# A change to a kernel

A Trainium2 kernel in raw Bass. Each change is traced through the code before it is run; then its result is given, and at the end why.

## The inputs

From the reference program:

~~~python
D_MODEL = 1024
BATCH = 1
SEQ = 256
DEPTH = 2
N_A_LAYERS = DEPTH // 2
N_B_LAYERS = DEPTH - N_A_LAYERS
DIFF_HEADS = 8
DIFF_SUB_DIM = D_MODEL // (2 * DIFF_HEADS)
DIFF_V_DIM = 2 * DIFF_SUB_DIM
SWA_Q_HEADS = 16
SWA_KV_HEADS = 2
SWA_HEAD_DIM = D_MODEL // SWA_Q_HEADS
SWA_GROUP = SWA_Q_HEADS // SWA_KV_HEADS
SWA_KV_WIDTH = SWA_KV_HEADS * SWA_HEAD_DIM
WINDOW = 128
BLOCK = 128
D_FF = 2816
ROPE_THETA = 500000.0
ROT_DIM = SWA_HEAD_DIM // 4
NORM_EPS = 1e-5
kernel_name = "yoco_diffattn_swa_sink_macaron"
_drawn_inputs = setup_inputs
def setup_inputs(seed: int = 0) -> dict:
    key = jax.random.key(seed)
    ks = iter(jax.random.split(key, 40))
    f32 = jnp.float32
    def dense(shape, fan_in):
        return jax.random.normal(next(ks), shape, f32) * (fan_in ** -0.5)
    def gain(shape):
        return 1.0 + 0.02 * jax.random.normal(next(ks), shape, f32)
    def small(shape, s):
        return s * jax.random.normal(next(ks), shape, f32)
    x = jax.random.normal(next(ks), (BATCH, SEQ, D_MODEL), f32)
    offsets = jax.random.randint(next(ks), (BATCH, 1), 0, 4096, dtype=jnp.int32)
    positions = jnp.arange(SEQ, dtype=jnp.int32)[None, :] + offsets
    return {
        "x": x,
        "positions": positions,
        "ln_ffn1": gain((DEPTH, D_MODEL)),
        "ffn1_w_gate": dense((DEPTH, D_MODEL, D_FF), D_MODEL),
        "ffn1_w_up": dense((DEPTH, D_MODEL, D_FF), D_MODEL),
        "ffn1_w_down": dense((DEPTH, D_FF, D_MODEL), D_FF),
        "ln_mix": gain((DEPTH, D_MODEL)),
        "ln_ffn2": gain((DEPTH, D_MODEL)),
        "ffn2_w_gate": dense((DEPTH, D_MODEL, D_FF), D_MODEL),
        "ffn2_w_up": dense((DEPTH, D_MODEL, D_FF), D_MODEL),
        "ffn2_w_down": dense((DEPTH, D_FF, D_MODEL), D_FF),
        "a_w_qkv": dense((N_A_LAYERS, D_MODEL, 3 * D_MODEL), D_MODEL),
        "a_w_o": dense((N_A_LAYERS, D_MODEL, D_MODEL), D_MODEL),
        "a_lambda_q1": small((N_A_LAYERS, DIFF_SUB_DIM), 0.1),
        "a_lambda_k1": small((N_A_LAYERS, DIFF_SUB_DIM), 0.1),
        "a_lambda_q2": small((N_A_LAYERS, DIFF_SUB_DIM), 0.1),
        "a_lambda_k2": small((N_A_LAYERS, DIFF_SUB_DIM), 0.1),
        "a_subln": gain((N_A_LAYERS, DIFF_V_DIM)),
        "b_w_q": dense((N_B_LAYERS, D_MODEL, D_MODEL), D_MODEL),
        "b_b_q": small((N_B_LAYERS, D_MODEL), 0.02),
        "b_sinks": small((N_B_LAYERS, SWA_Q_HEADS), 0.5),
        "b_w_o": dense((N_B_LAYERS, D_MODEL, D_MODEL), D_MODEL),
        "b_b_o": small((N_B_LAYERS, D_MODEL), 0.02),
        "kv_norm": gain((D_MODEL,)),
        "kv_w_k": dense((D_MODEL, SWA_KV_WIDTH), D_MODEL),
        "kv_b_k": small((SWA_KV_WIDTH,), 0.02),
        "kv_w_v": dense((D_MODEL, SWA_KV_WIDTH), D_MODEL),
        "kv_b_v": small((SWA_KV_WIDTH,), 0.02),
        "final_norm": gain((D_MODEL,)),
    }
def setup_inputs(seed=0):
    import zlib
    import numpy as np
    out = dict(_drawn_inputs(seed))
    spreads = {}
    factors = {'ln_ffn1': 4.238,
     'ln_ffn2': 6.343,
     'a_subln': 4.293,
     'b_b_q': 8.0,
     'b_sinks': 28.689,
     'b_b_o': 31.84,
     'kv_norm': 8.0,
     'kv_b_k': 59.708,
     'kv_b_v': 35.688,
     'final_norm': 7.506}
    for name, (base, spread) in spreads.items():
        noise = np.random.default_rng([zlib.crc32(name.encode()), seed]).standard_normal(out[name].shape)
        drawn = base * np.exp(spread * noise) if base else spread * noise
        out[name] = __import__('jax').numpy.asarray(drawn.astype(out[name].dtype))
    for name, factor in factors.items():
        out[name] = (out[name] * factor).astype(out[name].dtype)
    return out
~~~

## The kernel

This version passes the check below. Parts that the changes do not touch are left out, as marked.

~~~python
import math
from contextlib import ExitStack
import numpy as np
import concourse.bass as bass
from concourse import mybir
F32 = mybir.dt.float32
F32R = mybir.dt.float32r
BF16 = mybir.dt.bfloat16
I32 = mybir.dt.int32
ALU = mybir.AluOpType
ACT = mybir.ActivationFunctionType
AX = mybir.AxisListType
P = 128
D = 1024
SEQ = 256
FF = 2816
KT = D // P
NPOS = SEQ // P
BANK = 512
UNIT = 2048
UNITS_HELD = 4
CH = 256
N_CHUNK = FF // CH
FT = FF // P
# ... lines 25 to 27 left out
H_BLOCKS = N_CHUNK // 2
# ... lines 29 to 42 left out
U_KV = U_FFN2_0 + FFN_UNITS
U_FFN1_1 = U_KV + 1
U_WQ = U_FFN1_1 + FFN_UNITS
# ... lines 46 to 53 stand in the diff
VEC_RING = 3
class Tally:
    def __init__(self):
        self.n = {}
        self.turn = None
# ... lines 59 to 62 left out
    def last(self, key):
        n = self.n.get(key, 0)
        if self.turn is not None and key in self.per_turn:
# ... lines 66 to 68 left out
        self.turn, self.per_turn, self.before = turn, per_turn, dict(self.n)
# ... lines 70 to 74 left out
        self.turn = None
# ... lines 76 to 79 left out
        part = math.floor(rest / 2.0 ** e) * 2.0 ** e
# ... lines 81 to 83 left out
def trunk(nc, a, out):
    with ExitStack() as ctx:
        def sb(name, shape, dt=F32):
            return ctx.enter_context(nc.sbuf_tensor(name, shape, dt))
        def sem(name):
            return ctx.enter_context(nc.semaphore(name))
# ... lines 90 to 99 stand in the diff
        with nc.sbuf_tensor("att_2", [P, FT * SEQ], F32) as att_2:
            pass
# ... lines 102 to 113 stand in the diff
        gains = sb("gains", [P, 6 * KT])
        sinks = sb("sinks", [P, 2 * HEADS])
        negsink = sb("negsink", [P, 2 * HEADS])
# ... lines 117 to 122 left out
        ang = sb("ang", [P, NPOS, ROT // 2])
        turns = sb("turns", [P, NPOS, ROT // 2])
        whole = sb("whole", [P, NPOS, ROT // 2])
# ... lines 126 to 131 stand in the diff
        mask_b = sb("mask_b", [P, 2, P], BF16)
        ss = sb("ss", [P, NPOS])
        ss_part = sb("ss_part", [P, 2])
# ... lines 135 to 139 left out
        rden = sb("rden", [P, NPOS, HEADS, 2])
        sink_e = sb("sink_e", [P, NPOS, HEADS, 2])
        coef = sb("coef", [P, NPOS, HEADS])
# ... lines 143 to 150 stand in the diff
        a_mix = shared[:, 0:1024].rearrange("p (r n) -> p r n", r=2)
        lams = shared[:, 512:512 + 4 * HD].rearrange("p (i d) -> p i d", i=4)
        lamp = shared[:, 512 + 4 * HD:512 + 6 * HD].rearrange("p (i d) -> p i d", i=2)
        q_a = att_1[:, 0:2 * D].rearrange("p (t n) -> p t n", t=NPOS)
        k_a = att_1[:, 2 * D:4 * D].rearrange("p (t n) -> p t n", t=NPOS)
        v_a = att_2[:, 0:2 * D].rearrange("p (t n) -> p t n", t=NPOS)
# ... lines 157 to 164 stand in the diff
        landed = [xn[:, pos, 0:BANK] for pos in range(NPOS)]
        x_turned = [[silu[:, pos, :, :].rearrange("p j n -> p (j n)"), h[:, pos, :]] for pos in range(NPOS)]
# ... lines 167 to 170 left out
        last_turned = [h[:, pos, CH:2 * CH] for pos in range(NPOS)]
        last_bounce = nc.dram_tensor("h_last_bounce", (NPOS, P, CH), F32).ap()
        last_landed = [xn[:, pos, BANK:BANK + CH] for pos in range(NPOS)]
        qT = att_2[:, 2 * D:4 * D].rearrange("p (k s) -> p k s", k=HEADS)
        k_wide = [f[:, 4 * D:5 * D] for f in (att_1, att_2)]
        pT = att_1[:, 0:2 * D].rearrange("p (r n) -> p r n", r=2)
        kv_xn = h[:, :, :].rearrange("p a n -> p (a n)")
        probs = [silu[:, :, :, :].rearrange("p a b n -> p (a b n)"),
# ... lines 179 to 206 left out
        s_bounced = [sem(f"s_bounced{i}") for i in range(NPOS)]
# ... lines 208 to 210 left out
        s_last_bounced = [sem(f"s_last_bounced{i}") for i in range(NPOS)]
# ... lines 212 to 229 left out
        s_h_sums = sem("s_h_sums")
        s_h_sums_hi = sem("s_h_sums_hi")
# ... lines 232 to 234 left out
        s_t_hi = sem("s_t_hi")
        s_t_lo = sem("s_t_lo")
        s_t_used = sem("s_t_used")
# ... lines 238 to 241 left out
        s_pool = sem("s_pool")
# ... lines 243 to 253 left out
        s_kdup = sem("s_kdup")
# ... lines 255 to 263 left out
        def own(pos):
            return slice(P * pos, P * (pos + 1))
# ... lines 266 to 280 left out
        NORMS = ["ln_ffn1_0", "ln_mix_0", "ln_ffn2_0", "kv_norm", "ln_ffn1_1", "ln_mix_1", "ln_ffn2_1",
                 "final_norm"]
        RAW = ["ln_mix_0", "ln_ffn2_0", "kv_norm", "ln_ffn1_1", "ln_mix_1", "ln_ffn2_1"]
# ... lines 284 to 292 left out
        def gain_of(name, j):
            at = KT * RAW.index(name) + 4 * j
            return gains[:, at:at + 4]
        def hi_count(name, pos, kt):
            if pos == 0:
                return KT * FIRST_MOVES.index(name) + kt + 1
            at = KT * RAW.index(name) + kt + 1
            if name in ("kv_norm", "ln_ffn1_1"):
                at = KT * RAW.index("kv_norm") + KT * (kt // 4) + 4 * (name == "kv_norm") + kt % 4 + 1
            return at
        def gain_column(name, kt):
            at = KT * RAW.index(name) + kt
# ... lines 305 to 312 left out
        def rstd_count(name, pos):
            at = NORMS.index("kv_norm" if name == "ln_ffn1_1" else name)
# ... lines 315 to 341 left out
        def seven_no(f, n):
            return N_SEVEN * f + n + 1
        def raw_tile(u, k, j):
            return raw[:, slot(u), D * k + BANK * j:D * k + BANK * (j + 1)]
        def block_no(f, g):
            return H_BLOCKS * f + g + 1
# ... lines 348 to 358 left out
        def tile_of(view, kt):
            return view[:, kt // 4, BANK * (kt % 4):BANK * (kt % 4 + 1)]
# ... lines 361 to 366 left out
        def _(pe):
            uses = [0] * 8
            count = [0]
            def take(b, turn=None):
                if turn is not None:
                    pe.wait_ge(s_read[b], turn + uses[b])
                elif uses[b]:
# ... lines 374 to 381 left out
            def unit_ready(u, turn=None):
                pe.wait_ge(s_lo, u + 1 if turn is None else turn * UNITS_HELD + (u + 1))
            def columns_pass(u, half, pos, j, key, turn=None, part=None, name=None):
                in_halves = pos == 0 and turn is None and u in HALVED
                if in_halves:
                    pe.wait_ge(s_unit_half, HALVED.index(u) + 1)
                elif pos == 0:
# ... lines 389 to 392 left out
                ks = range(4) if part is None else (2 * part, 2 * part + 1)
# ... lines 394 to 397 left out
                for k, i in terms:
# ... lines 399 to 403 left out
                    cols = slice(BANK * k, BANK * (k + 1))
                    xs, ws = ((xT_hi, w_hi), (xT_hi, w_lo), (xT_lo, w_hi))[i]
                    mm = nc.tensor.matmul(bank[b][:, :], xs[:, kt, own(pos)], ws[:, slot(u), cols],
                                          start=(kt == 0 and i == 0), stop=(kt == KT - 1 and i == 2))
# ... lines 408 to 411 left out
                elif half == 1:
# ... lines 413 to 415 left out
            def last_rows_pass(u, kt0, key):
                for j in range(2):
                    for k in range(2):
                        kt = kt0 + k
                        cols = slice(D * k + BANK * j, D * k + BANK * (j + 1))
# ... lines 421 to 427 left out
            def rows_pass(u, kt0, n_kt, pos, lhs_hi, lhs_lo, key, part=None, lo_ready=None, first=None):
                if first is None:
# ... lines 430 to 432 left out
                elif pos == 0:
# ... lines 434 to 437 left out
                for k in range(2) if part is None else (part,):
                    kt = kt0 + k
                    for j in range(2):
                        cols = slice(D * k + BANK * j, D * k + BANK * (j + 1))
# ... lines 442 to 447 left out
                    for j in range(2):
                        cols = slice(D * k + BANK * j, D * k + BANK * (j + 1))
# ... lines 450 to 455 left out
                elif kt == n_kt - 1:
# ... lines 457 to 465 left out
            def seven(f, u, n):
                def a_tile(pos, k):
# ... lines 468 to 480 stand in the diff
                pe.wait_ge(s_t_lo, seven_no(f, n))
                for b in (4, 5, 6, 7) if begin else ():
# ... lines 483 to 485 left out
                three(acc(1, 0), a_tile(1, 1), t_tile(T4)).then_inc(s_t_used, 1)
# ... lines 487 to 499 left out
            def tiles(view, j):
                return [view[:, BANK * j + P * i:BANK * j + P * (i + 1)] for i in range(4)]
# ... lines 502 to 512 left out
            def ffn(f, u0, name, next_name):
# ... lines 514 to 516 left out
                def first_tile(kt, pos):
# ... lines 518 to 527 left out
                    for i, (xs, ws) in enumerate(((xT_hi, w_hi), (xT_hi, w_lo), (xT_lo, w_hi))):
                        mm = nc.tensor.matmul(bank[b][:, :], xs[:, kt, own(pos)], tile_of(ws, kt),
                                              start=(kt == 0 and i == 0), stop=(kt == KT - 1 and i == 2))
                    if pos == 1 and k == 3:
                        mm.then_inc(s_used, 1)
                    if pos == 0 and kt == KT - 1:
                        fill(mm, ("gu", f, 0, 0))
                    if kt == KT - 1:
# ... lines 536 to 571 left out
                at = count[0], list(uses)
                with pe.Fori(0, LOOP_TURNS) as turn:
                    turn_of(1, turn)
                assert count[0] - at[0] == FILLED_PER_TURN
                count[0] += FILLED_PER_TURN * (LOOP_TURNS - 1)
                for b in range(8):
                    uses[b] += (uses[b] - at[1][b]) * (LOOP_TURNS - 1)
                turn_of(4)
                gate_up(20, 1, 0, 5)
                def down(ts, pos):
                    for i in ts:
                        if (pos, i) == (1, 2 * H_BLOCKS - 2):
                            pe.wait_ge(s_hT_lo[1], block_no(f, H_BLOCKS - 1))
                        if i == DN_UNITS - 1:
                            pe.wait_ge(s_last_lo[pos], f + 1)
                        rows_pass(u0 + GU_UNITS + i, 2 * DN_ORDER[i], FT, pos, hT_hi, hT_lo, ("down", f),
                                  first=(i == 0))
                pe.wait_ge(s_hT_lo[0], block_no(f, H_BLOCKS - 1))
                down((0, 1), 0)
                pe.wait_ge(s_hT_lo[1], block_no(f, H_BLOCKS - 2))
                down((0, 1), 1)
                for i in range(2, SEVEN_END):
                    if i in SEVEN:
                        seven(f, u0 + GU_UNITS + i, SEVEN.index(i))
# ... lines 596 to 600 left out
                if next_name:
                    if f == 0:
                        pe.wait_ge(s_gain_rows, 16 * len(RAW))
                        take(6)
                        fill(nc.tensor.transpose(bank[6][:, 0:6 * KT], gain_rows, ident[0:6 * KT, 0:6 * KT]), ("gains",))
# ... lines 606 to 650 left out
            def p_transposes(layer, pos, r):
# ... lines 652 to 656 left out
                view = probs[r % 2].rearrange("p (i c k q) -> p i c k q", i=n, c=2, k=nk)
# ... lines 658 to 679 left out
            def turned_values(pos, r):
# ... lines 681 to 687 left out
                for i in range(0, n, 2):
                    at = P * (first_head + i)
# ... lines 690 to 822 left out
            for pos in range(NPOS):
                for i in range(4):
                    if pos == 0 and i == 2:
                        pe.wait_ge(s_kdup, 2)
# ... lines 827 to 850 left out
        def _(sp):
            def load(u, parts, turn=None):
                if u >= UNITS_HELD:
                    n = u - UNITS_HELD + 1
                    sp.wait_ge(s_lo, n if turn is None else turn * UNITS_HELD + n)
                for i, (dst, src) in enumerate(parts):
                    sp.dma_start(dst, src).then_inc(s_raw[slot(u)], 16)
            def h_out(f, pos, g):
                sp.wait_ge(s_turned[pos], block_no(f, g))
                sp.dma_start(bounce[pos], turned[pos]).then_inc(s_bounced[pos], 16)
            def h_in(f, pos, g):
                sp.wait_ge(s_bounced[pos], block_no(f, g) * 16)
# ... lines 863 to 866 left out
            def h_last_out(f, pos):
                sp.wait_ge(s_last_turned[pos], f + 1)
                sp.dma_start(last_bounce[pos], last_turned[pos]).then_inc(s_last_bounced[pos], 16)
            def h_last_in(f, pos):
                sp.wait_ge(s_last_bounced[pos], (f + 1) * 16)
# ... lines 872 to 891 left out
            def ffn(f, u0, name, w_gate, w_up, w_down, l, *vectors):
# ... lines 893 to 898 left out
                for i, (kt0, kt1) in enumerate(FIRST_PARTS) if f == 0 else ():
                    dst = raw[:, kt0 // 4, BANK * (kt0 % 4):BANK * (kt0 % 4 + kt1 - kt0)].rearrange(
                        "p (k g c) -> p k g c", k=kt1 - kt0, g=2)
                    for g, w in enumerate((gate, up)):
                        if g == 0 or i >= 2:
                            sp.dma_start(dst[:, :, g, :], w[:, kt0:kt1, 0:CH]).then_inc(first_full(i), 16)
# ... lines 905 to 915 left out
                def down(*ts):
                    view = w_down[l].rearrange("(k p) n -> p k n", p=P)
                    for i in ts:
                        u = u0 + GU_UNITS + i
                        dst = raw[:, slot(u), :].rearrange("p (k n) -> p k n", k=2)
                        if i - UNITS_HELD in SEVEN:
                            sp.wait_ge(s_t_sums, seven_no(f, SEVEN.index(i - UNITS_HELD)))
# ... lines 923 to 966 left out
            def rows(u0, n, w):
                view = w.rearrange("(k p) n -> p k n", p=P)
# ... lines 969 to 982 left out
            def columns(u0, n_chunks, w, name):
                view = w.rearrange("(k p) n -> p k n", p=P)
# ... lines 985 to 994 left out
            def vector(name, u0):
                src = {"b_b_q": a["b_b_q"][0:1], "b_b_o": a["b_b_o"][0:1], "final_norm": a["final_norm"].unsqueeze(0)}[name]
                n = VECS.index(name)
                sp.wait_ge(s_used, u0 + GU_UNITS + SEVEN[n] + 1)
                sp.dma_start(vec[:, n, :], src.to_broadcast([P, D])).then_inc(s_vec[n], 16)
# ... lines 1000 to 1019 left out
            sp.dma_start(out[0, own(1), BANK:D], xn[:, 1, BANK:D]).then_inc(s_out, 16)
            sp.wait_ge(s_out, 16 * 3)
        @block.gpsimd
        def _(pool):
# ... lines 1024 to 1061 left out
            for i, name in enumerate(RAW):
                src = {"ln_mix_0": a["ln_mix"][0], "ln_ffn2_0": a["ln_ffn2"][0], "kv_norm": a["kv_norm"],
                       "ln_ffn1_1": a["ln_ffn1"][1], "ln_mix_1": a["ln_mix"][1], "ln_ffn2_1": a["ln_ffn2"][1]}[name]
                pool.dma_start(gain_rows[KT * i:KT * (i + 1), :],
# ... lines 1066 to 1101 left out
            def rope(view, n, pos):
# ... lines 1103 to 1107 left out
                nc.gpsimd.tensor_tensor(straight, view[:, :, 0:ROT], c, ALU.mult).then_inc(s_pool, 1)
                t.next("pool")
                for i in range(2):
                    nc.gpsimd.tensor_tensor(crossed[:, :, half * i:half * (i + 1)],
                                            view[:, :, half * (1 - i):half * (2 - i)],
# ... lines 1113 to 1116 left out
                return nc.gpsimd.tensor_tensor(view[:, :, 0:ROT], straight, crossed, ALU.add)
# ... lines 1118 to 1120 left out
            for which, view in enumerate((q_a, k_a)):
                for pos in range(NPOS):
                    for j in range(2):
                        in_sbuf(pool, ("qkv", which, j, pos))
                        cols = slice(BANK * j, BANK * (j + 1))
                        rope(view[:, pos, cols].rearrange("p (g d) -> p g d", d=HD), HEADS, pos).then_inc(s_rope, 1)
                        t.next("rope")
            def sub_norm_scale(pos, j):
                heads = slice(4 * j, 4 * j + 4)
# ... lines 1130 to 1141 left out
            for pos in range(NPOS):
# ... lines 1143 to 1147 left out
                ins.then_inc(s_kdup, 1)
            norm_scale(0)
            norm_scale(1)
            for pos in range(NPOS):
                for j in range(2):
                    in_sbuf(pool, ("q_b", j, pos))
                    cols = slice(BANK * j, BANK * (j + 1))
# ... lines 1155 to 1162 left out
        def _(act):
            act.dma_start(first_rows, a["ln_ffn1"][0, :].rearrange("(k p) -> k p", p=P)).then_inc(s_first_rows, 16)
            first_up = a["ffn1_w_up"][0].rearrange("(k p) f -> p k f", p=P)
            for kt in range(2):
                act.dma_start(tile_of(raw, kt)[:, CH:2 * CH], first_up[:, kt, 0:CH]).then_inc(first_full(kt), 16)
            def split(u, turn=None):
                if u >= N_UNITS:
                    return
                grow = 0 if turn is None else turn
                act.wait_ge(s_raw[slot(u)], grow * 32 + 32 * (u // UNITS_HELD + 1))
                if u >= UNITS_HELD:
                    n = u - UNITS_HELD + 1
                    act.wait_ge(s_used, n if turn is None else turn * UNITS_HELD + n)
                nc.scalar.activation(w_parts(u)[0], raw[:, slot(u), :], ACT.Copy).then_inc(s_hi, 1)
            def split_with_t1(u, f, n):
                act.wait_ge(s_t1, seven_no(f, n))
# ... lines 1179 to 1189 stand in the diff
                    if t.last(key):
                        act.wait_ge(done, t.last(key))
            def square(pos, key=None):
                if key is None:
# ... lines 1194 to 1201 left out
            def x_hi(name, key=None):
                for j in range(2):
# ... lines 1204 to 1207 left out
                    nc.scalar.activation(x_parts(name)[0][:, 4 * j:4 * j + 4, own(0)],
                                         y_of(name, j).rearrange("p (t s) -> p t s", t=4),
                                         ACT.Copy).then_inc(s_y_hi, 1)
            def landed_hi(name, pos, j):
                act.wait_ge(s_x_landed[pos][j], 16 * H_READS * (move_no(name, pos) + 1))
                for kt in range(4 * j, 4 * j + 4):
                    nc.scalar.activation(squares(x_parts(name)[0], pos, kt), landed_tile(pos, kt), ACT.Copy,
                                         scale=gain_column(name, kt)).then_inc(s_land_hi[pos], 1)
            def ffn(f, u0, name, aside=None):
                def silu_gate(pos, j, g, turn=None):
                    if pos == 0:
                        n = filled["gu", f, g, j]
                        act.wait_ge(s_filled, n if turn is None else turn * FILLED_PER_TURN + n)
                    else:
                        n = u0 + 4 * g + 2 * j + 2
                        act.wait_ge(s_used, n if turn is None else turn * UNITS_HELD + n)
                    nc.scalar.activation(silu_of(pos, j, g), bank[acc(pos, j)][:, 0:CH], ACT.Silu,
                                         scale=rstd[:, pos:pos + 1]).then_inc(s_silu, 1)
                def h_hi(pos, g, turn=0):
                    act.wait_ge(s_hT[pos], (block_no(f, g) + turn) * 16 * H_READS)
                    nc.scalar.activation(hT_hi[:, bass.ds((g + turn) * 4, 4), own(pos)].rearrange("p t (q s) -> p t q s", q=4),
                                         landed[pos].rearrange("p (q t s) -> p t q s", q=4, t=4),
                                         ACT.Copy).then_inc(s_hipart, 1)
                def h_last_hi(pos):
                    act.wait_ge(s_last_hT[pos], (f + 1) * 16 * H_READS)
                    nc.scalar.activation(hT_hi[:, FT - 2:FT, own(pos)].rearrange("p t (q s) -> p t q s", q=4),
                                         last_landed[pos].rearrange("p (q t s) -> p t q s", q=4, t=2),
                                         ACT.Copy).then_inc(s_hipart, 1)
                def turn_of(g, turn=None):
# ... lines 1237 to 1247 left out
                    if g:
                        h_hi(1, g - 1, 0 if turn is None else turn)
# ... lines 1250 to 1252 left out
                    split(u0 + 4 * g + 6, turn)
                    split(u0 + 4 * g + 7, turn)
# ... lines 1255 to 1262 stand in the diff
                    silu_gate(1, 0, 0)
                    split(4)
# ... lines 1265 to 1277 left out
                with act.Fori(0, LOOP_TURNS) as turn:
                    turn_of(1, turn)
# ... lines 1280 to 1297 stand in the diff
                if aside:
                    aside()
# ... lines 1300 to 1310 left out
            def copy_bank(dst, b, sem_full, n, scale=1.0):
                act.wait_ge(sem_full, n)
                return nc.scalar.activation(dst, bank[b][:, :], ACT.Copy, scale=scale)
            def transposed(dst, b, key):
                copy_bank(dst, b, s_filled, filled[key]).then_inc(s_read[b], 1)
            def scaled(pos, r):
# ... lines 1317 to 1320 left out
                for c in range(2):
                    for i in range(n):
                        ins = nc.scalar.activation(p[:, i, c, :], p[:, i, c, :], ACT.Copy,
                                                   scale=rden[:, pos, n * r + i, c:c + 1])
                    ins.then_inc(s_scaled, 1)
            def exps(layer, pos, r, cs=(0, 1)):
                sinks_of = slice(per_bank(pos) * r, per_bank(pos) * (r + 1))
# ... lines 1328 to 1344 left out
            def p_transposed(layer, pos, r):
                for c in (1,) if layer == 0 else (0, 1):
                    at = 0 if layer == 0 else BANK * c
                    transposed(pT[:, r % 2, at:at + BANK], pair(r)[c], ("pT", layer, pos, r, c))
            def first_split(kt):
                part = [kt0 <= kt < kt1 for kt0, kt1 in FIRST_PARTS].index(True)
                act.wait_ge(first_full(part), 32)
                nc.scalar.activation(tile_of(w_hi, kt), tile_of(raw, kt), ACT.Copy
                                     ).then_inc(s_hi if kt % 4 == 3 else s_part_hi, 1)
            def first_hi(pos, j):
                in_sbuf(act, ("xT", "ln_ffn1_0", pos, j))
                nc.scalar.activation(xT_hi[:, 4 * j:4 * j + 4, own(pos)],
                                     xn[:, pos, BANK * j:BANK * (j + 1)].rearrange("p (k s) -> p k s", k=4),
                                     ACT.Copy).then_inc(s_hipart, 1)
# ... lines 1359 to 1398 left out
            projection(0, 0, 1, q_a[:, 0, BANK:D])
# ... lines 1400 to 1404 left out
            projection(0, 1, 1, q_a[:, 1, BANK:D])
            projection(1, 0, 0, k_a[:, 0, 0:BANK])
            projection(1, 0, 1, k_a[:, 0, BANK:D])
# ... lines 1408 to 1414 left out
            projection(1, 1, 1, k_a[:, 1, BANK:D])
# ... lines 1416 to 1418 left out
            projection(2, 0, 1, v_a[:, 0, BANK:D])
# ... lines 1420 to 1434 left out
            def o_hi(layer, pos, j):
                act.wait_ge(s_filled, filled["oT", layer, pos, j])
                src = bank[o_bank(layer, pos, j)][:, :].rearrange("p (k s) -> p k s", k=4)
                nc.scalar.activation(xT_hi[:, 4 * j:4 * j + 4, own(pos)], src, ACT.Copy).then_inc(s_o_hi, 1)
# ... lines 1439 to 1462 left out
            projection(2, 1, 1, v_a[:, 1, BANK:D])
# ... lines 1464 to 1519 left out
            for j in range(2):
                cols = slice(BANK * j, BANK * (j + 1))
# ... lines 1522 to 1526 left out
            nc.scalar.activation(xn[:, 1, 0:BANK], xn[:, 1, 0:BANK], ACT.Copy, scale=rstd[:, 1:2]).then_inc(s_last, 1)
# ... lines 1528 to 1530 left out
        def _(dve):
# ... lines 1532 to 1535 left out
            def split(u, turn=None):
                if u >= N_UNITS:
                    return
                dve.wait_ge(s_hi, u + 1 if turn is None else turn * UNITS_HELD + (u + 1))
                hi, lo = w_parts(u)
                nc.vector.tensor_tensor(lo, raw[:, slot(u), :], hi.bitcast(F32), ALU.subtract).then_inc(s_lo, 1)
            def t_first(f, u, n):
                dve.wait_ge(s_raw[slot(u)], 32 * (u // UNITS_HELD + 1))
                nc.vector.tensor_tensor(raw_tile(u, 0, 1), raw_tile(u, 0, 1), raw_tile(u, 0, 0),
                                        ALU.add).then_inc(s_t1, 1)
# ... lines 1546 to 1568 stand in the diff
                nc.vector.tensor_tensor(s_raw_tile(3), a_tile(1, 0), a_tile(0, 0), ALU.subtract)
                nc.vector.tensor_tensor(s_raw_tile(4), a_tile(0, 1), s_raw_tile(2),
                                        ALU.subtract).then_inc(s_h_sums, 1)
            def a_copied(pos):
                nc.vector.tensor_copy(a_copy[pos].rearrange("p (t q s) -> p t q s", t=2, q=4),
# ... lines 1574 to 1583 stand in the diff
                    ins.then_inc(s_dve, 1)
                    t.next("dve")
                def into_x(pos, j, src, scale):
                    cols = slice(BANK * j, BANK * (j + 1))
# ... lines 1588 to 1590 left out
                nc.vector.tensor_tensor(p6_less, bank[5][:, :], p1_copy, ALU.subtract).then_inc(s_read[5], 1)
                counted(into_x(0, 0, p1_copy, 0.5))
                in_sbuf(dve, ("seven", f, 5))
                nc.vector.tensor_tensor(p5_more, bank[7][:, :], p6_less, ALU.add).then_inc(s_read[7], 1)
                counted(into_x(1, 0, p6_less, -0.5))
                in_sbuf(dve, ("seven", f, 7))
                counted(into_x(0, 1, p5_more, 0.5))
                counted(into_x(1, 1, p5_more, 0.5))
# ... lines 1599 to 1604 left out
            def split_half(u, part, first=s_wo_half):
                dve.wait_ge(s_hi, u + 1)
                cols = slice(D * part, D * (part + 1))
# ... lines 1608 to 1623 left out
            def landed_lo(name, pos):
                hi, lo = x_parts(name)
                for kt in range(KT):
# ... lines 1627 to 1633 left out
            def residual_turned(key, pos, scale, u_last, u_between=None):
# ... lines 1635 to 1638 left out
                for j in range(2):
                    cols = slice(BANK * j, BANK * (j + 1))
# ... lines 1641 to 1649 left out
                    if j == 0 and u_between is not None:
                        split(u_between)
            def residual(key, pos, scale, u_last):
# ... lines 1653 to 1656 left out
                for j in range(2):
                    cols = slice(BANK * j, BANK * (j + 1))
# ... lines 1659 to 1661 left out
            def boundary(key, u_last, u0, name, scale=0.5):
                residual_turned(key, 0, scale, u_last)
                if name == "ln_mix_0":
                    dve.wait_ge(s_filled, filled["gains",])
                    nc.vector.tensor_copy(gains[:, :], bank[6][:, 0:6 * KT]).then_inc(s_read[6], 1)
# ... lines 1667 to 1679 left out
            def ffn(f, u0, name):
                def mul(pos, j, g=0):
                    dve.wait_ge(s_silu, t.next("silu"))
                    b = acc(pos, j)
                    nc.vector.scalar_tensor_tensor(out=h[:, pos, CH * j:CH * (j + 1)], in0=bank[b][:, CH:2 * CH],
# ... lines 1685 to 1692 left out
                def h_lo(pos, g, turn=0):
                    dve.wait_ge(s_hipart, t.next("hipart"))
                    tile = bass.ds((g + turn) * 4, 4)
# ... lines 1696 to 1699 left out
                def h_last_turned(pos):
                    b, n = taken["gu", f, H_BLOCKS, 0, pos]
                    dve.wait_ge(s_read[b], n)
                    nc.vector.transpose(last_turned[pos].rearrange("p (q t s) -> p t q s", q=4, t=2),
                                        h[:, pos, 0:CH].rearrange("p (t q s) -> p t q s", t=2, q=4)
# ... lines 1705 to 1711 left out
                def turn_of(g, turn=None):
# ... lines 1713 to 1715 left out
                    h_turned(0, g, 0 if turn is None else turn)
                    if g == 0 and name == "ln_ffn1_1":
                        landed_lo("kv_norm", 1)
                    split(u0 + 4 * g + 4, turn)
# ... lines 1720 to 1726 stand in the diff
                    mul(1, 0)
                    if g == 0 and name == "ln_ffn1_1":
# ... lines 1729 to 1731 left out
                    split(u0 + 4 * g + 7, turn)
                    mul(1, 1)
# ... lines 1734 to 1746 stand in the diff
                    dve.wait_ge(s_rstd, rstd_count(name, 1))
                    mul(1, 0)
# ... lines 1749 to 1758 left out
                    a_copied(0)
# ... lines 1760 to 1765 left out
                with dve.Fori(0, LOOP_TURNS) as turn:
                    t.enter(turn, {"silu": 4, "hipart": 2, "dve": 4})
# ... lines 1768 to 1770 left out
                t_first(f, u0 + 24, 0)
                h_last_turned(0)
                dve.wait_ge(s_turned[1], block_no(f, H_BLOCKS - 1))
                split(u0 + 24)
                mul(1, 0, 5)
# ... lines 1776 to 1795 stand in the diff
                n, keys = per_bank(pos), P * (pos + 1)
                mask = (mask_a, mask_b)[layer][:, 1 - pos:2, :].rearrange("p b k -> p (b k)")
# ... lines 1798 to 1802 left out
                elif layer == 1 and pos == 1:
# ... lines 1804 to 1817 left out
            def combine(pos, r):
                n, keys = per_bank(pos), P * (pos + 1)
                heads = slice(n * r, n * (r + 1))
# ... lines 1821 to 1832 left out
            def reciprocals(pos, r):
                heads = slice(per_bank(pos) * r, per_bank(pos) * (r + 1))
# ... lines 1835 to 1839 left out
            def scaled(pos, r):
                n, keys = per_bank(pos), P * (pos + 1)
                heads = slice(n * r, n * (r + 1))
# ... lines 1843 to 1854 left out
            def output(pos, j):
                heads, b = slice(4 * j, 4 * j + 4), acc(pos, j)
# ... lines 1857 to 1870 left out
            def o_lo(layer, pos, j):
                b = o_bank(layer, pos, j)
                dve.wait_ge(s_o_hi, o_count(layer, pos, j))
                nc.vector.tensor_tensor(xT_lo[:, 4 * j:4 * j + 4, own(pos)],
                                        bank[b][:, :].rearrange("p (k s) -> p k s", k=4),
                                        xT_hi[:, 4 * j:4 * j + 4, own(pos)].bitcast(F32),
# ... lines 1877 to 1911 left out
            def first_lo(pos, j):
                dve.wait_ge(s_hipart, t.next("hipart"))
                tile = slice(4 * j, 4 * j + 4)
                nc.vector.tensor_tensor(xT_lo[:, tile, own(pos)],
                                        xn[:, pos, BANK * j:BANK * (j + 1)].rearrange("p (k s) -> p k s", k=4),
                                        xT_hi[:, tile, own(pos)].bitcast(F32), ALU.subtract).then_inc(s_first_lo, 1)
# ... lines 1918 to 1926 left out
            nc.vector.tensor_copy(first, bank[2][:, 0:KT]).then_inc(s_first, 1)
# ... lines 1928 to 2016 left out
            def biased(pos):
# ... lines 2018 to 2020 left out
                nc.vector.tensor_tensor(x[:, pos, :], x[:, pos, :], vec[:, vo, :], ALU.add).then_inc(s_bo, 1)
# ... lines 2022 to 2076 left out
            nc.vector.scalar_tensor_tensor(out=xn[:, 1, BANK:D], in0=x[:, 1, BANK:D], scalar=rstd[:, 1:2],
                                           in1=vec[:, v, BANK:D], op0=ALU.mult, op1=ALU.mult).then_inc(s_xn, 1)
# ... lines 2079 to 2095 left out
~~~

## The check

Each version is built for the chip and then run in the instruction-level simulator with its race detector on. The run must end, and the outputs must be finite and agree with the reference within bounds. A version can fail by a data race, a semaphore race, a deadlock, NaN or inf, wrong values, a read of memory that it has not written, or a refusal by the build. The simulator fills memory that was never written with NaN and refuses most reads of bytes that still belong to an earlier tile.

## Change 1, to the kernel above

~~~diff
--- before.py
+++ after.py
@@ -46,8 +46,8 @@
 U_WO_B = U_WQ + 4
 U_FFN2_1 = U_WO_B + 4
 N_UNITS = U_FFN2_1 + FFN_UNITS
-DN_ORDER = [1, 3, 0, 5, 2, 6, 4, 7, 8, 9, 10]
-SEVEN = [2, 4, 6]
+DN_ORDER = [1, 3, 0, 5, 2, 4, 6, 7, 8, 9, 10]
+SEVEN = [2, 4, 5, 6]
 N_SEVEN = len(SEVEN)
 SEVEN_END = SEVEN[-1] + 1
 VECS = ["b_b_q", "b_b_o", "final_norm"]
@@ -90,10 +90,15 @@
         raw = sb("raw", [P, UNITS_HELD, UNIT])
         w_hi = sb("w_hi", [P, UNITS_HELD, UNIT], F32R)
         w_lo = sb("w_lo", [P, UNITS_HELD, UNIT], F32R)
+        T_FLOATS = 2 * KT * SEQ + 4 * NPOS * CH
+        with nc.sbuf_tensor("t_raw", [P, T_FLOATS], F32) as t_raw:
+            pass
+        with nc.sbuf_tensor("t_split", [P, T_FLOATS], F32R) as t_split:
+            pass
         xT_hi = sb("xT_hi", [P, KT, SEQ], F32R)
-        with nc.sbuf_tensor("t_raw", [P, KT * SEQ], F32) as t_raw:
-            pass
         xT_lo = sb("xT_lo", [P, KT, SEQ], F32R)
+        silu = sb("silu", [P, NPOS, 2, CH])
+        h = sb("h", [P, NPOS, 2 * CH])
         with nc.sbuf_tensor("att_1", [P, FT * SEQ], F32) as att_1:
             pass
         hT_hi = sb("hT_hi", [P, FT, SEQ], F32R)
@@ -102,12 +107,14 @@
         hT_lo = sb("hT_lo", [P, FT, SEQ], F32R)
         x = sb("x", [P, NPOS, D])
         xn = sb("xn", [P, NPOS, D])
+        with nc.sbuf_tensor("last_sums_raw", [P, BANK], F32) as last_sums_raw:
+            pass
+        with nc.sbuf_tensor("last_sums_lo", [P, BANK], F32R) as last_sums_lo:
+            pass
         junk = sb("junk", [P, D], BF16)
         with nc.sbuf_tensor("vec", [P, VEC_RING, D], F32) as vec:
             pass
         h_sums = sb("h_sums", [P, VEC_RING, 2, BANK], F32R)
-        silu = sb("silu", [P, NPOS, 2, CH])
-        h = sb("h", [P, NPOS, 2 * CH])
         shared = sb("shared", [P, 1536])
         bkv = sb("bkv", [P, 2 * KVW])
         gsub = sb("gsub", [P, KVW])
@@ -126,6 +133,8 @@
         half_sin = sb("half_sin", [P, NPOS, ROT // 2])
         cos2 = sb("cos2", [P, NPOS, 2, ROT // 2])
         sin2 = sb("sin2", [P, NPOS, 2, ROT // 2])
+        with nc.sbuf_tensor("last_sums_hi", [P, BANK], F32R) as last_sums_hi:
+            pass
         rot = sb("rot", [P, 2, 2 * HEADS, ROT])
         ident = sb("ident", [P, P])
         mask_a = sb("mask_a", [P, 2, P], BF16)
@@ -143,8 +152,19 @@
         oss = sb("oss", [P, NPOS, HEADS])
         oms = sb("oms", [P, NPOS, HEADS])
         orstd = sb("orstd", [P, NPOS, HEADS])
-        t_hi = xT_hi[:, :, :].rearrange("p k s -> p (k s)")
-        t_lo = xT_lo[:, :, :].rearrange("p k s -> p (k s)")
+        def t_of(view, n, part):
+            at = (2 * (n % 2) + part) * 3 * BANK
+            return view[:, at:at + 3 * BANK]
+        def h_sums_of(n, part, turn=None):
+            if n == N_SEVEN - 1:
+                return (last_sums_hi, last_sums_lo)[part][:, :]
+            if turn is None:
+                return h_sums[:, n, part, :]
+            return h_sums[:, bass.ds(turn, 1), part, :].rearrange("p o n -> p (o n)")
+        def h_sums_raw(n, turn=None):
+            if n == N_SEVEN - 1:
+                return last_sums_raw[:, :]
+            return vec[:, bass.ds(turn, 1), BANK:D].rearrange("p o n -> p (o n)")
         kvb = shared[:, 0:512].rearrange("p (t n) -> p t n", t=NPOS)
         kdup = shared[:, 512:1024].rearrange("p (t g e d) -> p t g e d", t=NPOS, g=2, e=2)
         kT_b = shared[:, 1024:1536].rearrange("p (g s) -> p g s", g=2)
@@ -157,8 +177,7 @@
         first_rows = shared[0:KT, 0:P]
         first = shared[:, P:P + KT]
         gain_rows = shared[0:6 * KT, 1024:1024 + P]
-        p1_copy, p6_less = [silu[:, pos, :, :].rearrange("p j n -> p (j n)") for pos in range(NPOS)]
-        p5_more = h[:, 0, :]
+        p1_copy, p6_less, p5_more = [t_raw[:, BANK * i:BANK * (i + 1)] for i in range(3)]
         a_copy = [shared[:, 1280:1536], shared[:, 1024:1280]]
         turned = [silu[:, pos, :, :].rearrange("p j n -> p (j n)") for pos in range(NPOS)]
         bounce = nc.dram_tensor("h_bounce", (NPOS, P, BANK), F32).ap()
@@ -468,13 +487,12 @@
                     kt = 2 * DN_ORDER[SEVEN[n]] + k
                     return hT_hi[:, kt, own(pos)], hT_lo[:, kt, own(pos)]
                 def s_tile(i):
-                    return h_sums[:, n, 0, P * (i - 1):P * i], h_sums[:, n, 1, P * (i - 1):P * i]
+                    return [h_sums_of(n, part)[:, P * (i - 1):P * i] for part in range(2)]
                 def b_tile(k, j):
                     cols = slice(D * k + BANK * j, D * k + BANK * (j + 1))
                     return w_hi[:, slot(u), cols], w_lo[:, slot(u), cols]
                 def t_tile(i):
-                    cols = slice(BANK * i, BANK * (i + 1))
-                    return t_hi[:, cols], t_lo[:, cols]
+                    return [t_of(t_split, n, part)[:, BANK * i:BANK * (i + 1)] for part in range(2)]
                 T2, T4, T3 = range(3)
                 begin, end = n == 0, n == N_SEVEN - 1
                 pe.wait_ge(s_h_sums_lo, seven_no(f, n))
@@ -1179,11 +1197,10 @@
                 split(u)
             def t_high(f, n):
                 act.wait_ge(s_t_sums, seven_no(f, n))
-                nc.scalar.activation(t_hi[:, 0:3 * BANK], t_raw[:, 0:3 * BANK], ACT.Copy).then_inc(s_t_hi, 1)
-            def h_sums_high(f, turn):
-                act.wait_ge(s_h_sums, turn + seven_no(f, 0))
-                nc.scalar.activation(h_sums[:, bass.ds(turn, 1), 0, :], vec[:, bass.ds(turn, 1), BANK:D],
-                                     ACT.Copy).then_inc(s_h_sums_hi, 1)
+                nc.scalar.activation(t_of(t_split, n, 0), t_of(t_raw, n, 1), ACT.Copy).then_inc(s_t_hi, 1)
+            def h_sums_high(f, n, turn=None):
+                act.wait_ge(s_h_sums, seven_no(f, n) if turn is None else turn + seven_no(f, 0))
+                nc.scalar.activation(h_sums_of(n, 0, turn), h_sums_raw(n, turn), ACT.Copy).then_inc(s_h_sums_hi, 1)
             t = Tally()
             def junk_free():
                 for key, done in (("ss", s_ss), ("oss", s_oss)):
@@ -1255,8 +1272,8 @@
                     silu_gate(1, 1, g, turn)
                     h_hi(0, g, 0 if turn is None else turn)
                     silu_gate(0, 0, g + 1, turn)
-                    if turn is not None:
-                        h_sums_high(f, turn)
+                    if turn is not None or g == 4:
+                        h_sums_high(f, g - 1, turn)
                 def first_turn():
                     silu_gate(0, 0, 0)
                     act.wait_ge(s_rstd, rstd_count(name, 1))
@@ -1280,18 +1297,18 @@
                 turn_of(4)
                 split_with_t1(u0 + 24, f, 0)
                 silu_gate(1, 0, 5)
+                split(u0 + 25)
                 t_high(f, 0)
-                split(u0 + 25)
                 split_with_t1(u0 + 26, f, 1)
+                t_high(f, 1)
                 h_hi(1, 4)
-                split(u0 + 27)
-                t_high(f, 1)
-                split_with_t1(u0 + 28, f, 2)
+                split_with_t1(u0 + 27, f, 2)
+                t_high(f, 2)
+                split_with_t1(u0 + 28, f, 3)
+                t_high(f, 3)
                 h_last_hi(0)
                 h_last_hi(1)
-                split(u0 + 29)
-                t_high(f, 2)
-                for i in range(30, 33):
+                for i in range(29, 33):
                     split(u0 + i)
                 act.wait_ge(s_used, u0 + GU_UNITS + SEVEN_END)
                 nc.scalar.activation(p1_copy, bank[4][:, :], ACT.Copy).then_inc(s_read[4], 1)
@@ -1546,23 +1563,26 @@
             def t_sums(f, u, n):
                 if n == 0:
                     dve.wait_ge(s_used, u - SEVEN[0])
+                elif n == 1:
+                    for pos in range(NPOS):
+                        dve.wait_ge(s_bounced[pos], block_no(f, H_BLOCKS - 1) * 16)
+                        dve.wait_ge(s_last_bounced[pos], (f + 1) * 16)
                 else:
-                    dve.wait_ge(s_t_used, seven_no(f, n) - 1)
+                    dve.wait_ge(s_t_used, seven_no(f, n - 2))
                 dve.wait_ge(s_t1, seven_no(f, n))
-                t2, t4, t3 = [t_raw[:, BANK * i:BANK * (i + 1)] for i in range(3)]
+                t2, t4, t3 = [t_of(t_raw, n, 1)[:, BANK * i:BANK * (i + 1)] for i in range(3)]
                 link(nc.vector.tensor_tensor(t2, raw_tile(u, 0, 1), raw_tile(u, 1, 1), ALU.add))
                 nc.vector.tensor_tensor(t4, t2, raw_tile(u, 1, 0), ALU.add)
                 nc.vector.tensor_tensor(t3, t2, raw_tile(u, 0, 0), ALU.subtract).then_inc(s_t_sums, 1)
             def t_low(f, n):
                 dve.wait_ge(s_t_hi, seven_no(f, n))
-                cols = slice(0, 3 * BANK)
-                nc.vector.tensor_tensor(t_lo[:, cols], t_raw[:, cols], t_hi[:, cols].bitcast(F32),
+                nc.vector.tensor_tensor(t_of(t_split, n, 1), t_of(t_raw, n, 1), t_of(t_split, n, 0).bitcast(F32),
                                         ALU.subtract).then_inc(s_t_lo, 1)
-            def h_sum(f, turn):
+            def h_sum(f, n, turn=None):
                 def a_tile(pos, k):
                     return a_copy[pos][:, P * k:P * (k + 1)]
                 def s_raw_tile(i):
-                    return vec[:, bass.ds(turn, 1), BANK + P * (i - 1):BANK + P * i].rearrange("p o n -> p (o n)")
+                    return h_sums_raw(n, turn)[:, P * (i - 1):P * i]
                 dve.wait_ge(s_dve, t.last("dve"))
                 link(nc.vector.tensor_tensor(s_raw_tile(1), a_tile(1, 0), a_tile(1, 1), ALU.subtract))
                 link(nc.vector.tensor_tensor(s_raw_tile(2), a_tile(0, 0), s_raw_tile(1), ALU.subtract))
@@ -1574,10 +1594,9 @@
                                       landed[pos].rearrange("p (q t s) -> p t q s", q=4, t=4)[:, 0:2, :, :]
                                       ).then_inc(s_dve, 1)
                 t.next("dve")
-            def h_sum_low(f, turn):
-                dve.wait_ge(s_h_sums_hi, turn + seven_no(f, 0))
-                buf = bass.ds(turn, 1)
-                nc.vector.tensor_tensor(h_sums[:, buf, 1, :], vec[:, buf, BANK:D], h_sums[:, buf, 0, :].bitcast(F32),
+            def h_sum_low(f, n, turn=None):
+                dve.wait_ge(s_h_sums_hi, seven_no(f, n) if turn is None else turn + seven_no(f, 0))
+                nc.vector.tensor_tensor(h_sums_of(n, 1, turn), h_sums_raw(n, turn), h_sums_of(n, 0, turn).bitcast(F32),
                                         ALU.subtract).then_inc(s_h_sums_lo, 1)
             def seven_added(f):
                 def counted(ins):
@@ -1720,7 +1739,7 @@
                     split(u0 + 4 * g + 5, turn)
                     if g:
                         h_lo(1, g - 1, 0 if turn is None else turn)
-                    if turn is not None:
+                    if turn is not None or g == 4:
                         a_copied(1)
                     if g == 0:
                         dve.wait_ge(s_rstd, rstd_count(name, 1))
@@ -1734,13 +1753,14 @@
                     h_turned(1, g, 0 if turn is None else turn)
                     h_lo(0, g, 0 if turn is None else turn)
                     mul(0, 0)
-                    if turn is not None:
-                        h_sum(f, turn)
+                    if turn is not None or g == 4:
+                        h_sum(f, g - 1, turn)
                     if turn is not None:
                         dve.wait_ge(s_h_sums, turn + seven_no(f, 0))
-                    a_copied(0)
-                    if turn is not None:
-                        h_sum_low(f, turn)
+                    if g < 4:
+                        a_copied(0)
+                    if turn is not None or g == 4:
+                        h_sum_low(f, g - 1, turn)
                 def first_turn():
                     dve.wait_ge(s_rstd, rstd_count(name, 0))
                     mul(0, 0)
@@ -1776,20 +1796,24 @@
                 h_last_turned(1)
                 t_sums(f, u0 + 24, 0)
                 t_first(f, u0 + 26, 1)
+                split(u0 + 25)
                 t_low(f, 0)
-                split(u0 + 25)
+                t_sums(f, u0 + 26, 1)
                 split(u0 + 26)
-                t_sums(f, u0 + 26, 1)
+                t_low(f, 1)
+                t_first(f, u0 + 27, 2)
+                split(u0 + 27)
+                t_sums(f, u0 + 27, 2)
                 h_lo(1, 4)
-                t_first(f, u0 + 28, 2)
-                t_low(f, 1)
-                split(u0 + 27)
+                t_first(f, u0 + 28, 3)
+                t_low(f, 2)
+                t_sums(f, u0 + 28, 3)
                 split(u0 + 28)
-                t_sums(f, u0 + 28, 2)
+                t_low(f, 3)
+                split(u0 + 29)
                 h_last_lo(0)
                 h_last_lo(1)
-                t_low(f, 2)
-                for i in range(29, 33):
+                for i in range(30, 33):
                     split(u0 + i)
                 seven_added(f)
             def maxima(layer, pos, r):
~~~

### Trace

1. Hunks in order.
- Constants: `SEVEN` gains a fourth entry, `N_SEVEN` = 4, `DN_ORDER` swaps entries 5 and 6.
- Allocation: `t_raw` and `t_split` become aliases of 6144 floats over `xT_hi`, `xT_lo`, `silu`, `h`; `last_sums_raw` and `last_sums_lo` lie at `junk`; `last_sums_hi` lies at `rot`.
- Helpers `t_of`, `h_sums_of`, `h_sums_raw`; `p1_copy`, `p6_less`, `p5_more` move to `t_raw[0:1536]`.
- PE `seven`: reads the new views.
- ACT: `t_high` and `h_sums_high` use the new views, an extra call at `g == 4`, a reordered tail.
- DVE: new waits in `t_sums`, new views in `t_low`, `h_sum`, `h_sum_low`, an extra sum at `g == 4`, a reordered tail.
- SP, through the constants: `down`'s wait on `s_t_sums`, and `vector`'s `SEVEN[n]`.

2. Layout. `T_FLOATS` = 2·8·256 + 4·2·256 = 6144. In floats: `xT_hi` 0–2048, `xT_lo` 2048–4096, `silu` 4096–5120, `h` 5120–6144. Even n: part 0 is 0–1536, part 1 is 1536–3072. Odd n: part 0 is 3072–4608, part 1 is 4608–6144, which ends at the bound. Net space is unchanged, since `silu` and `h` only move and the aliases are released at once.

3. Do the released aliases land where intended, and do they fit? `last_sums_raw` and `last_sums_lo` are each 2048 B and both start at `junk`, which is 1024 × 2 B = 2048 B. They alias each other, so `h_sum_low` at n = 3 subtracts in place, element for element. `rot` is 2 × 16 × 16 floats = 512 floats with HEADS = 8 and ROT = 16, matching `BANK`. All operands are SBUF on ACT, DVE or PE.

4. Counts. `LOOP_TURNS` = 3 (g = 1, 2, 3, then `turn_of(4)`). `s_h_sums` rises three times in the loop and once at g = 4, giving 4 per ffn. For f = 0 the loop waits are 1, 2, 3 and the g = 4 wait is `seven_no(0, 3)` = 4; for f = 1 they are 5 to 8. Units: 26 + 7 + … with `GU_UNITS` = 22 give SEVEN units u0+24, 26, 27, 28, as in both tails. `DN_ORDER` at those entries is 0, 2, 4, 6, so kt pairs (0,1), (4,5), (8,9), (12,13): the first two tiles of blocks 0 to 3, which is what `a_copied` takes with `[:, 0:2]`. The order remains a permutation of 0 to 10.

5. The tally entered in the loop, `"dve": 4`, is unchanged: two `a_copied` and two `link` per turn. At g = 4, `a_copied(1)` follows `h_lo(1, 3)`, and `a_copy[0]` comes from the loop's last trip. `h_sum` opens with `dve.wait_ge(s_dve, t.last("dve"))`, which covers both copies. The dropped `a_copied(0)` at g = 4 carried no wait that is printed.

6. Same-engine neighbours of `a_copied(1)` at g = 4. It overwrites `a_copy[1]`, last read by trip 3's `h_sum`; `dve.wait_ge(s_h_sums, turn + seven_no(f, 0))` in that trip closes this. `h_sum_low` at n = 3 waits for `s_h_sums_hi` = 4, which follows ACT's wait on `s_h_sums` = 4, so the in-place subtract is ordered after both the DVE writes and the ACT read.

7. Does `junk` collide? Earlier ACT squares into `junk` produce `ss`, which `rstd` needs, and DVE waits on `s_rstd` for pos 1 before g = 0 ends. Later squares follow the residual, which follows PE's `seven` reads. `square`'s body is partly left out. `rot` is used by Pool's rope in attention, whose results PE consumes before the ffn and which come after the ffn's residual.

8. Which names hold which bytes? PE reads `t_split` written by `t_high` and `t_low` under `t_split`. `t_low` reads `t_of(t_raw, n, 1)`, written by `t_sums` under `t_raw`, and rewrites those bytes under `t_split`. `p1_copy`, `p6_less` and `p5_more` are written under `t_raw` before being read. PE reads `last_sums_lo` after `h_sum_low` writes it. `silu` and `h` are rewritten by the next ffn's `silu_gate` and `mul`. `kv_xn` lies in `h`; its writer is left out.

9. `t_sums` n = 0 writes 1536–3072, in `xT_hi` and `xT_lo`, behind `s_used ≥ u0 + 22`, so all gate-up reads are done. `t_high(0)` writes 0–1536 behind `s_t_sums`. `t_low` waits on `s_t_hi`, so ACT's read precedes the in-place write.

10. `t_sums` n = 1 writes 4608–6144: `silu[:, 1]` and all of `h`. Readers are the bounce DMAs from `turned[pos]` and `last_turned[pos]`, and `h_turned`, `h_last_turned`, `mul`. The waits on `s_bounced[pos]` (5·16 = 80 for f = 0) and `s_last_bounced[pos]` (16) cover the DMAs. The latter implies `s_last_turned`, hence completion of `h_last_turned`, which follows `mul(·, 0, 5)` and so the last `silu_gate`. `t_high(1)` writes 3072–4608, including `silu[:, 0]`, behind `s_t_sums` = 2, which inherits these waits.

11. Is `s_bounced` ambiguous for a second waiter? SP's `h_in` waits on each count before the next `h_out` can be enabled, and the values waited for are the totals for that ffn, so no later increment can meet them.

12. n = 2 and 3 wait on `s_t_used ≥ seven_no(f, n-2)`. The printed increment rides on the T4 product; matmuls complete in program order, as the Trainium skill's TensorE page states. Whether T2 and T3 come before it is in lines 483–485 and 487–499, which are left out; one increment per `seven` served the same role with all three tiles before.

13. Deadlock? DVE's `t_sums(1)` needs SP's `h_last_out`. SP's order among `h_last_out` and `load` is left out. The load of u0+28 waits on `s_t_sums` = 1 and `s_lo ≥ u0+25`, both met earlier. The load of u0+29 needs `s_lo ≥ u0+26`, and DVE's `split(u0+25)` now precedes `t_sums(1)`, so it is free. Only a load of u0+30 ahead of `h_last_out` would close a cycle.

14. ACT `split_with_t1(u0+27)` needs `s_used ≥ u0+24`: PE's `down((0,1),1)` needs `s_hT_lo[1]` for block 3 only. `split(u0+28)` needs `s_used ≥ u0+25`, from `seven(0)`, whose `s_t_lo` = 1 is early. Unit u0+25 (`DN_ORDER[3]` = 5, block 2) needs no late `h_lo`. DVE `t_sums(2)` waits for `seven(0)` only; `t_sums(3)` waits for `seven(1)`, which needs splits up to u0+26 and `t_low(1)`, all earlier. ACT `h_hi(1, 4)` precedes DVE's `h_lo(1, 4)` need, and `s_hipart` order is kept. `h_last_lo` comes before `split(u0+30)`, which needs only `seven(1)`.

15. `p1_copy` writes 0–512 behind `s_used ≥ u0+29`, after `seven(3)`; the chain covers `t_split` part 0 of n = 2. `vector` waits `SEVEN[n]` for n ≤ 2: u0+25, 27, 28, each after the `seven` that reads `h_sums[:, n]`.

16. Weighing: no fault follows from the printed lines. The riskiest new access is `t_sums(1)` writing over `silu` and `h`, closed by the `s_bounced` and `s_last_bounced` waits. The remaining risk sits in the unseen SP order and the position of the `s_t_used` increment. The version is expected to pass.

Verdict before the run: it passes the check (chance of passing: 62 in 100).

### Result

The version failed with a data race.

~~~text
RaceCondition: Single-core race (core 0)
WRITE(last_sums_hi) without proper synchronization with prior op READ(rot) which is Pool instruction #142, but this WRITE is only synchronized with Pool instructions through #132.
Prior Instruction I-5118 :  PL TensorTensor wait:S[s_pool]>=86 out=[dt.float32@shared_set+256:[[1536, 128], [64, 2], [1, 16]]] in=[dt.float32@rot_set:[[512, 128], [1, 32]], dt.float32@rot_set+256:[[512, 128], [1, 32]]] op=AluOpType.add  update:S[s_pool]++1
Current Instruction I-6068 : ACT Activation wait:S[s_h_sums]>=12 out=[dt.float32r@last_sums_hi_set:[[512, 128], [1, 512]]] in=[dt.float32@last_sums_raw_set:[[512, 128], [1, 512]], 0, 1, 0] func=ActivationFunctionType.Copy  update:S[s_h_sums_hi]++1
~~~

## Trying a fix

The message sets ACT's write of `last_sums_hi`, at `s_h_sums` >= 12, against Pool instruction #142, a read of `rot`; ACT is ordered only after Pool #132. `seven_no(2, 3)` is 12: the write belongs to the g = 4 turn of the third ffn, `ln_ffn1_1`. Pool's output `shared+256` with two groups of 64 is `kvb` at position 1, the shared keys' `rope`. PE first waits for `s_kdup` 2 before the layer-b transposes, after this ffn. Step 7 counted only attention's rope. The diff line placing `last_sums_hi` over `rot` set it off. ACT needs a wait for Pool. `s_kdup` reaches 2 after both key ropes, and later readers inherit the order, so `h_sums_high` is the place. No other alias shows this slip.

~~~diff
--- before.py
+++ after.py
@@ -1200,4 +1200,6 @@
                 nc.scalar.activation(t_of(t_split, n, 0), t_of(t_raw, n, 1), ACT.Copy).then_inc(s_t_hi, 1)
             def h_sums_high(f, n, turn=None):
+                if f == 2 and turn is None:
+                    act.wait_ge(s_kdup, 2)
                 act.wait_ge(s_h_sums, seven_no(f, n) if turn is None else turn + seven_no(f, 0))
                 nc.scalar.activation(h_sums_of(n, 0, turn), h_sums_raw(n, turn), ACT.Copy).then_inc(s_h_sums_hi, 1)
~~~

The wait puts ACT's write behind both key duplications and so behind Pool's last use of `rot` before the query ropes. It changes no count or space. The keys likely reach Pool during or before the first turn, so no cycle should arise; a left-out Pool wait on later ffn work would deadlock. The fourth ffn follows the query ropes through attention. Its remaining accesses and the final values have not been seen, which leaves a moderate risk of a hidden second fault. Chance of passing: 82 in 100.

The patched version passed the check.

The run confirms that the wait closes the reported race and brings no deadlock or wrong value in the simulator; the patched version was not run on a chip. It cures the fault and keeps the whole change. ACT's copy at `g == 4` of the third ffn may no longer run ahead of the key duplication. That PE "first" waits there for `s_kdup`, and that both key ropes precede its count of 2, rest partly on left-out lines.

## Why change 1 failed

The rule, from the Trainium skill's architecture page: engines run in parallel and are ordered only by semaphores. In the earlier kernel no other printed name covered `rot`, so Pool's own order and waits were enough.

On a chip nothing orders the pair either. A late Pool add would read overwritten bytes and corrupt K; whether timing ever allows it is not run.

The trace in hindsight. Step 7 closed the suspicion with: "`rot` is used by Pool's rope in attention, whose results PE consumes before the ffn and which come after the ffn's residual." It assumed that every rope sits inside an attention phase and named no semaphore.

The printed constants show otherwise: `U_KV = U_FFN2_0 + FFN_UNITS` and `U_FFN1_1 = U_KV + 1` put the KV projection directly before ffn 2, and DVE runs `landed_lo("kv_norm", 1)` inside that ffn's turn `g == 0`. The printed `ROT_DIM = SWA_HEAD_DIM // 4` points to a rotary part in the sliding-window layer, and Pool's loop ending in `ins.then_inc(s_kdup, 1)` stands before the `q_b` ropes. No printed wait on `s_kdup` lies in any `ffn`. The rope call on `kvb` is left out, so the step should have left `rot` open for f = 2. Step 16 then ranked the wrong access as riskiest. Step 4's "26 + 7 + …" is stray; the units u0+24, 26, 27, 28 are right.

To carry over. When a new buffer is aliased over another engine's scratch tile, list every use of that scratch. For each call of the new writer, name the semaphore wait, or the chain of waits, that orders it after the last earlier access to the scratch, and name the one that orders the next write of the scratch after the last use of the new buffer. Side work that overlaps the next phase, like the K rope here, is not covered by phase order.
